# A change to a kernel

A Trainium2 kernel in raw Bass. Each change is traced through the code before it is run; then its result is given, and at the end why.

## The inputs

From the reference program:

~~~python
D_MODEL = 1024
BATCH = 1
SEQ = 256
DEPTH = 2
DN_HEADS = 8
DN_DK = 128
DN_DV = 128
DN_CONV = 4
DN_CHUNK = 64
SB_HEADS = 8
SB_DH = 64
SB_BLOCK = 128
D_FF = 3584
N_EXPERTS = 8
TOP_K = 2
MOE_BLOCK = 128
EPS = 1e-6
N_DENSE = (DEPTH + 1) // 2
N_MOE = DEPTH // 2
N_BRANCH = 2
DN_QK = DN_HEADS * DN_DK
DN_V = DN_HEADS * DN_DV
SB_W = SB_HEADS * SB_DH
_WIDTHS = (2 * DN_QK + DN_V, DN_V, DN_HEADS, DN_HEADS, SB_W, SB_W, SB_W, N_BRANCH * D_MODEL)
IN_COLS = sum(_WIDTHS)
SPLIT_AT = tuple(int(s) for s in np.cumsum(_WIDTHS)[:-1])
DEPTH_2 = 1
N_MEM = 256
SSD_D_INNER = D_MODEL
SSD_HEAD_DIM = 64
SSD_HEADS = SSD_D_INNER // SSD_HEAD_DIM
SSD_GROUPS = 4
SSD_HEADS_PER_GROUP = SSD_HEADS // SSD_GROUPS
SSD_STATE = 128
SSD_CONV = 4
SSD_CHUNK = 128
SSD_CONV_DIM = SSD_D_INNER + 2 * SSD_GROUPS * SSD_STATE
DIL_PAIRS = ((128, 1), (512, 4), (2048, 16))
DIL_HEADS_PER_GROUP = 4
DIL_HEAD_DIM = 64
DIL_HEADS = len(DIL_PAIRS) * DIL_HEADS_PER_GROUP
MEM_HEADS = 4
OFF_Z = 0
def setup_inputs(seed=0):
    out = dict(first_inputs(seed))
    for name, value in second_inputs(seed + 1).items():
        if name != "x":
            out[name + "_2"] = value
    return out
def setup_inputs(seed=0):
    import zlib
    import numpy as np
    out = dict(_drawn_inputs(seed))
    spreads = {}
    factors = {'dn_out_norm': 2.702,
     'router_b': 3.534,
     'dil_q_norm_w_2': 5.625,
     'dil_k_norm_w_2': 4.982,
     'mem_norm_w_2': 5.187,
     'mem_q_norm_w_2': 7.384,
     'mem_k_norm_w_2': 6.007,
     'ssd_conv_b_2': 8.0,
     'ssd_d_2': 8.0,
     'ssd_norm_w_2': 5.355,
     'norm_ffn_w_2': 3.814}
    for name, (base, spread) in spreads.items():
        noise = np.random.default_rng([zlib.crc32(name.encode()), seed]).standard_normal(out[name].shape)
        drawn = base * np.exp(spread * noise) if base else spread * noise
        out[name] = __import__('jax').numpy.asarray(drawn.astype(out[name].dtype))
    for name, factor in factors.items():
        out[name] = (out[name] * factor).astype(out[name].dtype)
    return out
~~~

## The kernel

This version passes the check below. Parts that the changes do not touch are left out, as marked.

~~~python
from contextlib import ExitStack
import numpy as np
import concourse.bass as bass
from concourse import mybir
F32 = mybir.dt.float32
U32 = mybir.dt.uint32
I32 = mybir.dt.int32
F32R = mybir.dt.float32r
ALU = mybir.AluOpType
ACT = mybir.ActivationFunctionType
AX = mybir.AxisListType
P = 128
T = 256
TT = T // P
D = 1024
KC = D // P
EPS = 1e-6
NEG = -1.0e30
R = 3
# ... lines 20 to 25 left out
NE = 8
# ... lines 27 to 44 left out
NK = 128
# ... lines 46 to 105 left out
class Kern:
# ... lines 107 to 117 left out
        self.ps = ctx.enter_context(nc.psum_tensor("psum_all", [P, 8, 512], F32))
# ... lines 119 to 132 left out
    def issue(self, sp, upto):
        upto = min(upto, len(self.value))
        for name, g0, n, loads, each in self.groups:
            lo, hi = max(self.issued, g0), min(upto, g0 + n)
# ... lines 137 to 174 left out
    def signals(self, n):
        return [next(self.sems) for _ in range(n)]
# ... lines 177 to 193 left out
def half(ps, b):
    return ps[:, b // 2, (b % 2) * T:(b % 2) * T + T]
# ... lines 196 to 204 left out
        self.squared, self.summed, self.mean, self.root, self.inverse, self.normed, self.ready, self.made, self.split = signals
# ... lines 206 to 242 left out
def project(k, name, src, norm, parts, h, dest, ahead=R, conv=None, extra=None):
    H = 2
    HALF = SLOT // 2
    with ExitStack() as ctx:
# ... lines 247 to 253 left out
        with k.stage(name) as st:
            block = st.block
            nm.begin(st.signals(9), half(k.ps, 12))
            high_made, low_made, copied, scaled, step, convolved, done = st.signals(7)
# ... lines 258 to 278 left out
            def _(pe):
                nm.sums(pe)
                for i, (g, blk) in enumerate(panels):
                    if i >= R:
                        pe.wait_ge(copied, i - R + 1)
                    hi = high[:, i % H].rearrange("p (c n) -> p c n", c=KC)
                    lo = k.low[:, g % R].rearrange("p (c n) -> p c n", c=KC)
# ... lines 286 to 373 left out
def place_rows(ps, rows, p0=0):
# ... lines 375 to 386 left out
def prologue(k):
    a = k.a
    with ExitStack() as ctx:
# ... lines 390 to 392 left out
        with k.stage("prologue") as st:
            block = st.block
            in_tables, in_rows, in_x, rows_zero, turned, moved, exp_a = st.signals(7)
# ... lines 396 to 465 left out
class ModulationSums:
# ... lines 467 to 492 left out
    def units(self, dve, s):
        if s + 1 >= len(self.upto):
            return
        for u in range(self.upto[s], self.upto[s + 1]):
            dve.wait_ge(self.arrived[u % self.n_buf], 16 * (u // self.n_buf + 1))
            for e in range(2):
                self.chunk(dve, u // 4, 2 * (u % 4) + e, self.buf[:, u % self.n_buf, e])
# ... lines 500 to 550 left out
def rms(k, name, src, out, scale, shift=None, upto=0):
    with ExitStack() as ctx:
        sq = k.sb(f"sq_{name}", [P, KC, T], ctx=ctx)
        rs = k.sb(f"rs_{name}", [P, T], ctx=ctx)
        with k.stage(name) as st:
            block = st.block
            squared, summed, mean, root, chain, done = st.signals(6)
# ... lines 558 to 629 left out
def delta_heads(k, l, gcol, grow, bcol, brow):
    n, ia, w, rows = DNH, 2 * l, k.wba[:, l], 16
    x = k.proj[:, Q0:Q0 + 16]
    with ExitStack() as ctx:
# ... lines 634 to 640 left out
        with k.stage(f"delta_heads{l}") as st:
            block = st.block
            projected, biased, act_chain, logged, dve_chain, sums, turned, turned_out, spread, moved, has_beta, cleared = st.signals(12)
            squared, summed, mean, root, inverse, unit_spread, unit = st.signals(7)
# ... lines 645 to 735 left out
def delta_rule(k, l):
    H = DNH
    SYS = [(c, hh) for c in range(TT) for hh in (0, 4)]
    with ExitStack() as ctx:
# ... lines 740 to 754 left out
        with k.stage(f"delta_products{l}") as st:
            block = st.block
            turned, taken, multiplied, spread, decayed, chain, facs, facs_e, in_level, ends, parted = st.signals(11)
# ... lines 758 to 819 left out
        with k.stage(f"delta_inverse{l}") as st:
            block = st.block
            masked, right, copied, both, updated = st.signals(5)
# ... lines 823 to 953 left out
    with ExitStack() as ctx:
        sq = k.sb(f"sq_out{l}", [P, 8, T], ctx=ctx)
        rs = k.sb(f"rs_out{l}", [P, T], ctx=ctx)
        with k.stage(f"delta_norm{l}") as st:
            block = st.block
            squared, summed, mean, root, inverse, spreaded, weighed, done = st.signals(8)
# ... lines 960 to 994 left out
def to_tokens(k, name, blk0, n, out):
    with k.stage(name) as st:
        turned, moved = st.signals(2)
# ... lines 998 to 1012 left out
class StickBreaking:
    W = T + P
    H = SBH
# ... lines 1016 to 1115 left out
def branches(k, name, parts, gates, wout, gate, ahead=R, H=2):
# ... lines 1117 to 1121 left out
    with ExitStack() as ctx:
# ... lines 1123 to 1134 left out
        with k.stage(name) as st:
            block = st.block
            opened, made, taken, chain, source_made, source_split, high_made, low_made, merged_made, merged_split = st.signals(10)
# ... lines 1138 to 1316 left out
class DenseSwiglu:
# ... lines 1318 to 1323 left out
    def bound(self, pe, first):
        for b in range(4):
            mm = pe.matmul(self.k.ps[:, 4 + b, :], self.zero[:, 0:P], self.zero[:], start=first, stop=not first,
                           skip_group_check=True)
        return mm
    def products(self, pe, it):
# ... lines 1330 to 1343 left out
        for j in range(4):
            pe.wait_ge(self.hidden, it * 4 + (j + 2))
            for d in range(KC):
                mm = pe.matmul(self.acc[d], w2[:, j, d * P:(d + 1) * P], self.hid[:, j], start=False, stop=False,
                               skip_group_check=True)
# ... lines 1349 to 1377 left out
def ffn(k, norm, gate):
    F = FF // 512
    HALF = SLOT // 2
    with ExitStack() as ctx:
# ... lines 1382 to 1390 left out
        with k.stage("ffn") as st:
# ... lines 1392 to 1394 left out
            zeroed, high_made, low_made, silued, gated, hid_made, hid_split, out_done, added = st.signals(9)
# ... lines 1396 to 1423 left out
            def _(pe):
# ... lines 1425 to 1432 left out
                def up(u):
                    for h in range(2):
                        if u > 0:
                            pe.wait_ge(gated, 2 * (u - 1) + h + 1)
                        for q in range(2):
                            pe.wait_ge(low_made, count(q, h, u))
                            hi, lo = (t[:, q, h].rearrange("p (c n) -> p c n", c=KC) for t in (high, low))
# ... lines 1440 to 1447 left out
                def down(u):
                    for h in range(2):
                        pe.wait_ge(low_made, count(2, h, u))
                        pe.wait_ge(hid_split, 2 * u + h + 1)
                        hi, lo = (t[:, 2, h].rearrange("p (b n) -> p b n", b=2) for t in (high, low))
                        for j in range(2):
                            for d in range(KC):
                                for w, x in ((hi, hid_high), (hi, hid_low), (lo, hid_high)):
                                    mm = pe.matmul(acc[d], w[:, j, d * P:(d + 1) * P], x[:, u % 2, 2 * h + j], start=False, stop=False,
                                                   skip_group_check=True)
# ... lines 1458 to 1544 left out
def moe(k, gate, weight, gathered, scatter, largest):
    F = FF // 512
    rounds = NE * F
    with ExitStack() as ctx:
# ... lines 1549 to 1555 left out
        with k.stage("moe") as st:
            block = st.block
            zeroed, out_done, added, w1_used, w3_used, down_used, *dense = st.signals(10)
            silued, hidden, turned, turned_high, copied, out_moved, tokens_high, tokens_in = st.signals(8)
            high_made, low_made = st.signals(R), st.signals(R)
# ... lines 1561 to 1613 left out
            def _(pe):
# ... lines 1615 to 1620 left out
                with pe.If(tokens <= P):
                    def up(e, f):
# ... lines 1623 to 1625 left out
                        for q in range(2):
                            pe.wait_ge((silued, hidden)[q], it + 1)
                            hi = high[:, q].rearrange("p (c n) -> p c n", c=KC)
                            lo = k.low[:, q].rearrange("p (c n) -> p c n", c=KC)
                            for c in range(KC):
                                if c % 4 == 0:
                                    pe.wait_ge(low_made[q], it * 2 + (c // 4 + 1))
# ... lines 1633 to 1637 left out
                    def turn(e, f):
                        it = e * F + f
                        pe.wait_ge(hidden, it + 2)
                        pe.wait_ge(copied, it + 1)
# ... lines 1642 to 1644 left out
                    def down(e, f):
                        it = e * F + f
                        pe.wait_ge(copied, it + 2)
                        if f == 0:
                            pe.wait_ge(out_moved, e + 1)
                        hi = high[:, 2].rearrange("p (b n) -> p b n", b=4)
                        lo = k.low[:, 2].rearrange("p (b n) -> p b n", b=4)
                        for j in range(4):
                            if j % 2 == 0:
                                pe.wait_ge(low_made[2], it * 2 + (j // 2 + 1))
# ... lines 1655 to 1675 left out
            def _(act):
# ... lines 1677 to 1679 left out
                with act.If(tokens <= P):
                    act.sem_inc(silued, 1)
                    act.sem_inc(out_moved, 1)
                    def split(q, it):
                        for h in range(2):
                            act.wait_ge(k.moe_in[q][h], it * 16 + (16 * F + 16))
                            act.activation(high[:, q, h * HALF:(h + 1) * HALF], k.ring[:, q, h * HALF:(h + 1) * HALF],
                                           ACT.Copy).then_inc(high_made[q], 1)
# ... lines 1688 to 1718 left out
            def _(dve):
                tokens = dve.value_load(largest[0:1, 0:1], min_val=0, max_val=T)
                dve.sem_inc(down_used, 4)
                with dve.If(tokens > P):
                    dve.sem_inc(mlp.hidden, 1)
                    over(dve, lambda e, it: mlp.gates(dve, e, it))
                with dve.If(tokens <= P):
                    dve.sem_inc(hidden, 1)
                    dve.sem_inc(turned, 1)
                    dve.sem_inc(copied, 1)
                    def split(q, it):
                        for h in range(2):
                            part = slice(h * HALF, (h + 1) * HALF)
                            dve.wait_ge(high_made[q], it * 2 + (h + 1))
                            dve.tensor_tensor(k.low[:, q, part], k.ring[:, q, part], high[:, q, part].bitcast(F32),
                                              ALU.subtract).then_inc(low_made[q], 1)
# ... lines 1735 to 1739 left out
                    def turned_part(it):
                        dve.wait_ge(turned_high, it + 1)
                        dve.tensor_tensor(turned_l[:], k.ps[:, 2, :].rearrange("p (j t) -> p j t", j=4), turned_h[:].bitcast(F32),
                                          ALU.subtract).then_inc(copied, 1)
# ... lines 1744 to 1760 left out
def router(k, weight, gathered, scatter, largest):
    with ExitStack() as ctx:
# ... lines 1763 to 1769 left out
        chosen = k.sb("token_chosen", [P, TT, NE], ctx=ctx)
# ... lines 1771 to 1776 left out
        with k.stage("router") as st:
            block = st.block
            scored, chain, apart, exped, weighed, turned, turned_out, spread, moved = st.signals(9)
# ... lines 1780 to 1806 left out
            def _(dve):
# ... lines 1808 to 1814 left out
                dve.tensor_tensor(pr[:, :, 1], top[:, :, 1], top[:, :, 0], ALU.subtract).then_inc(apart, 1)
                dve.wait_ge(exped, 1)
# ... lines 1817 to 1822 left out
                dve.tensor_tensor(wt[:], wt[:], w2[:], ALU.add).then_inc(weighed, 1)
# ... lines 1824 to 1828 left out
            def _(act):
                act.wait_ge(apart, 1)
                act.activation(pr[:, :, 1], pr[:, :, 1], ACT.Exp).then_inc(exped, 1)
# ... lines 1832 to 1834 left out
                act.activation(weight[:], place_rows(k.ps, P)[:, 8:16], ACT.Copy).then_inc(moved, 1)
        with k.stage("dispatch") as st:
            block = st.block
            ranked, chain, selected, rows_turned, rows_moved, weights_turned, bank_free, filled, moved = st.signals(9)
# ... lines 1839 to 1842 left out
            def _(pe):
# ... lines 1844 to 1847 left out
                pe.matmul(k.ps[:, 0, 2 * NE:3 * NE], k.ones, chosen[:, 1], start=False, stop=True).then_inc(ranked, 1)
# ... lines 1849 to 1858 left out
                for c in range(KC):
# ... lines 1860 to 1862 left out
                    if c > 1:
                        pe.wait_ge(moved, c - 1)
# ... lines 1865 to 1871 left out
            def _(dve):
                link = Chain(dve, chain)
                dve.wait_ge(ranked, 1)
# ... lines 1875 to 1883 left out
            def _(act):
# ... lines 1885 to 1889 left out
                for c in range(KC):
                    b = 6 if c % 2 == 0 else 2
                    act.wait_ge(filled, c + 1)
                    act.activation(gathered[:, :, c * P:(c + 1) * P], k.ps[:, b:b + 2, :].rearrange("p b (e s) -> p (b e) s", e=4), ACT.Copy).then_inc(moved, 1)
def memory_keys(k, mk, mv):
    with ExitStack() as ctx:
        mt = k.sb("memT", [P, KC, T], ctx=ctx)
        with ExitStack() as c2:
            rows = k.sb("mem_rows", [P, TT, D], ctx=c2)
            with k.stage("memory_load") as st:
                block = st.block
                in_mem, turned, moved = st.signals(3)
# ... lines 1902 to 1915 left out
                def _(act):
                    act.wait_ge(turned, 1)
                    act.activation(mt[:], place_rows(k.ps, P)[:, 0:KC], ACT.Copy).then_inc(moved, 1)
# ... lines 1919 to 1921 left out
        with k.stage("memory_k_move") as st:
            moved, = st.signals(1)
# ... lines 1924 to 1927 left out
            def _(act):
                act.activation(mk[:], k.proj[:, 0:6], ACT.Copy).then_inc(moved, 1)
        to_tokens(k, "memory_turn", 6, 6, mv)
def memory_unit(k, name, b0, w):
# ... lines 1932 to 1939 left out
    with ExitStack() as ctx:
# ... lines 1941 to 1943 left out
        with k.stage(name) as st:
            block = st.block
            squared, summed, mean, root, inverse, spreaded, done, paired = st.signals(8)
# ... lines 1947 to 1957 left out
            def _(pe):
# ... lines 1959 to 1961 left out
                mm.then_inc(summed, 1)
                pe.wait_ge(paired, 1)
                pe.wait_ge(inverse, 1)
                for b in range(6):
                    pe.matmul(half(k.ps, 8 + b), spread(b), rs[0:MH], start=True, stop=True).then_inc(spreaded, 1)
            @block.vector
            def _(dve):
                dve.wait_ge(summed, 1)
                dve.tensor_scalar(rs[0:MH], k.ps[0:MH, 0, 0:T], 1.0 / MD, EPS, ALU.mult, ALU.add).then_inc(mean, 1)
                dve.wait_ge(root, 1)
                dve.reciprocal(rs[0:MH], rs[0:MH]).then_inc(inverse, 1)
                for b in range(6):
# ... lines 1974 to 1976 left out
                    dve.scalar_tensor_tensor(x, x, k.col(w, b % 3, 1), half(k.ps, 8 + b), ALU.mult, ALU.mult).then_inc(done, 1)
def ssd(k):
    W = T + P
    with ExitStack() as ctx:
# ... lines 1981 to 1986 left out
        with k.stage("ssd_products") as st:
            block = st.block
            turned, multiplied, moved = st.signals(3)
# ... lines 1990 to 2003 left out
            def _(dve):
                dve.wait_ge(turned, 1)
                for i in range(TT):
                    src = place_rows(k.ps, P)[:, 0:8, i * P:(i + 1) * P].rearrange("p b (h e) -> p b h e", h=2)
                    dt = dtcol[:, i].rearrange("p (b h) -> p b h", b=8).unsqueeze(3).to_broadcast([P, 8, 2, 64])
                    dve.tensor_tensor(xdt[:, i].rearrange("p (b h e) -> p b h e", b=8, h=2), src, dt, ALU.mult).then_inc(moved, 1)
            @block.scalar
            def _(act):
                act.wait_ge(multiplied, 1)
                act.activation(cb[:], k.ps[:, 4:8, 0:W], ACT.Copy).then_inc(moved, 1)
        dec = k.sb("ssd_decay", [P, 4, W], ctx=ctx)
        with k.stage("ssd_heads") as st:
            block = st.block
            spread, placed, exped, chain, weights, out_ready, out_taken, opened = st.signals(8)
            H = SSH
# ... lines 2019 to 2022 left out
            def _(pe):
# ... lines 2024 to 2027 left out
                def mix(h):
# ... lines 2029 to 2034 left out
                    pe.matmul(o[:, P:T], xdt[:, 1, 64 * h:64 * h + 64], dec[:, h % 4, T:W], start=False, stop=True, skip_group_check=True).then_inc(out_ready, 1)
# ... lines 2036 to 2041 left out
            def _(dve):
                def place(h):
# ... lines 2044 to 2048 left out
                    dve.scalar_tensor_tensor(d[:, 0:P], r[:, 0:P], a0, k.neg_le, ALU.subtract, ALU.add).then_inc(placed, 1)
                    dve.tensor_scalar(d[:, P:T], r[:, P:T], a0, None, ALU.subtract).then_inc(placed, 1)
                    dve.scalar_tensor_tensor(d[:, T:W], r[:, P:T], a1, k.neg_le, ALU.subtract, ALU.add).then_inc(placed, 1)
                def times(h):
                    dve.wait_ge(exped, h + 1)
                    dve.tensor_tensor(dec[:, h % 4], dec[:, h % 4], cb[:, h // 4], ALU.mult).then_inc(weights, 1)
                def take(b):
                    dve.wait_ge(out_ready, 2 * b + 2)
                    dve.scalar_tensor_tensor(k.o[:, b], k.proj[:, XS0 + b], k.col("ssd_d", b, 1), k.ps[:, 4 + b % 2, 0:T],
                                             ALU.mult, ALU.add).then_inc(out_taken, 1)
# ... lines 2059 to 2066 left out
            def _(act):
                for h in range(H):
                    act.wait_ge(placed, 3 * h + 3)
                    act.activation(dec[:, h % 4], dec[:, h % 4], ACT.Exp).then_inc(exped, 1)
# ... lines 2071 to 2079 left out
def second_norms(k, masks, parts):
# ... lines 2081 to 2090 left out
    with ExitStack() as ctx:
# ... lines 2092 to 2102 left out
        with k.stage("second_norms") as st:
            block = st.block
            in_pos, in_masks, pos_f, positions, chain, angled, sined = st.signals(7)
# ... lines 2106 to 2136 left out
            def _(pe):
# ... lines 2138 to 2168 left out
                for b in range(4):
                    spread_mem(b, half(k.ps, (14, 15, 0, 1)[b])).then_inc(mem_spread, 1)
# ... lines 2171 to 2173 left out
                for b in range(4, 6):
                    spread_mem(b, half(k.ps, 2 + b - 4)).then_inc(mem_spread, 1)
                for g in range(SSG):
                    pe.matmul(half(k.ps, 4 + g), k.ident[:, SSD + g:SSD + g + 1].to_broadcast([P, P]), rs[:], start=True, stop=True).then_inc(ssd_spread, 1)
            @block.vector
            def _(dve):
                link = Chain(dve, chain)
# ... lines 2181 to 2187 left out
                link(dve.tensor_scalar(turn[:], turn[:], ROUND, None, ALU.add))
                link(dve.tensor_scalar(turn[:], turn[:], ROUND, None, ALU.subtract))
                for c in (PI_1, PI_2, PI_3):
                    link(dve.scalar_tensor_tensor(ang[:], turn[:], -c, ang[:], ALU.mult, ALU.add))
                dve.wait_ge(cleared, 1)
                for r0, n, bank, summed, count in ((DIL, 24, 0, dil_summed, 64), (SSD, SSG, 1, ssd_summed, 2 * P), (MEM, MH, 2, mem_summed, MD)):
                    dve.wait_ge(summed, 1)
                    dve.tensor_scalar(rs[r0:r0 + n], k.ps[r0:r0 + n, bank, 0:T], 1.0 / count, EPS, ALU.mult, ALU.add).then_inc(mean, 1)
                link(dve.tensor_scalar(sn[:], ang[:], PI_MAX, -PI_MAX, ALU.min, ALU.max))
                link(dve.tensor_scalar(cs[:], ang[:], float(np.pi / 2), None, ALU.add))
# ... lines 2198 to 2214 left out
                for b in range(4):
                    dve.wait_ge(mem_spread, b // 2 * 2 + 2)
                    unit_mem(b, half(k.ps, (14, 15, 0, 1)[b]))
                dve.wait_ge(sined, 2)
                for m in range(2):
# ... lines 2220 to 2224 left out
                    link(dve.tensor_tensor(y, y, tmp[:], ALU.add))
                for b in range(4, 6):
                    dve.wait_ge(mem_spread, 6)
                    unit_mem(b, half(k.ps, 2 + b - 4))
                dve.wait_ge(gated, 2)
                for b in range(8):
                    if b % 4 == 0:
                        dve.wait_ge(ssd_spread, b // 2 + 2)
                    dve.scalar_tensor_tensor(o[:, b], o[:, b], k.col("ssd_norm_2", b, 1), half(k.ps, 4 + b // 2), ALU.mult, ALU.mult).then_inc(ssd_done, 1)
class SoftmaxItems:
# ... lines 2235 to 2243 left out
    def begin(self, signals):
        (self.scored, self.taken, self.maxed, self.exped, self.chain, self.normed, self.turned, self.moved, self.mixed) = signals
        self.n_chain = 0
    def link(self, dve, ins):
        ins.then_inc(self.chain, 1)
        self.n_chain += 1
        dve.wait_ge(self.chain, self.n_chain)
# ... lines 2251 to 2254 left out
    def turn(self, pe, n):
        pe.wait_ge(self.normed, n + 1)
        if n:
            pe.wait_ge(self.moved, n)
# ... lines 2259 to 2261 left out
    def mix(self, pe, n):
        pe.wait_ge(self.moved, n + 1)
        self.mix_product(pe, n, self.pt).then_inc(self.mixed, 1)
    def largest(self, dve, n):
# ... lines 2266 to 2271 left out
        else:
            ins = dve.scalar_tensor_tensor(s[:, 0:w], self.scores[:, 0:w], self.scale, self.mask(n), ALU.mult, ALU.add)
# ... lines 2274 to 2278 left out
    def norm(self, dve, n):
        dve.wait_ge(self.exped, n + 1)
# ... lines 2281 to 2283 left out
        dve.tensor_scalar(s, s, r, None, ALU.mult).then_inc(self.normed, 1)
    def exp(self, act, n):
        act.wait_ge(self.maxed, n + 1)
        s = self.sc[:, n % 2, 0:self.width(n)]
        act.activation(s, s, ACT.Exp, bias=self.stats[:, 1, n % 2:n % 2 + 1], accum_out=self.stats[:, 2, n % 2:n % 2 + 1]).then_inc(self.exped, 1)
    def move(self, act, n):
# ... lines 2290 to 2292 left out
        act.activation(self.pt[:, 0:self.width(n)], self.turned_out[:, 0:self.width(n)], ACT.Copy).then_inc(self.moved, 1)
def attentions(k, mk, mv):
    with ExitStack() as ctx:
# ... lines 2296 to 2310 left out
        def mix(pe, n, pt):
            j, i = n // 2, n % 2
            r0 = 64 * (j % 2)
            out = half(k.ps, 12 + j // 2)[r0:r0 + 64, i * P:(i + 1) * P]
            for g in range(3):
                for kt in range(i + 1):
                    b = g * (i + 1) + kt
                    c0 = 64 * (4 * g + j)
                    mm = pe.matmul(out, vt[:, kt, c0:c0 + 64], pt[:, b * P:(b + 1) * P], start=(b == 0), stop=(b == 3 * (i + 1) - 1),
                                   skip_group_check=True)
# ... lines 2321 to 2323 left out
        def memory_score(pe, n, ps):
            pair, h, i = n // 4, n // 2 % 2, n % 2
            for m, (b, _, _, _) in enumerate(memory_pieces(n)):
# ... lines 2327 to 2329 left out
        def memory_mix(pe, n, pt):
            pair, h, i = n // 4, n // 2 % 2, n % 2
            for b, r0, nr, c0 in memory_pieces(n):
                out = half(k.ps, MEM_OUT[b])[r0:r0 + nr, i * P:(i + 1) * P]
                c = MD * (2 * pair + h) + c0
                for kt in range(2):
                    mm = pe.matmul(out, mv[:, kt, c:c + nr], pt[:, kt * P:(kt + 1) * P], start=(kt == 0), stop=(kt == 1),
                                   skip_group_check=True)
# ... lines 2338 to 2343 left out
        with k.stage("attentions") as st:
# ... lines 2345 to 2384 left out
            def _(act):
# ... lines 2386 to 2389 left out
                def take(pair):
                    act.wait_ge(mem.mixed, 4 * pair + 4)
                    for b in range(3):
                        act.activation(k.o[:, 10 + 3 * pair + b], half(k.ps, MEM_OUT[b]), ACT.Copy).then_inc(taken_out, 1)
# ... lines 2394 to 2414 left out
                for j in range(2):
                    act.activation(k.o[:, 8 + j], half(k.ps, 12 + j), ACT.Copy).then_inc(taken_out, 1)
PEER_RAW, PEER_HIGH, QUAD = 6, 3, 4
EXP_AT = 74
class PeerMemory:
    def __init__(self, k, ctx):
        self.k = k
        grid_at = -(-k.nc.sbuf_base // 32) * 32
        self.qt = k.nc.alloc_sbuf_tensor_at("peer_q", [P, 2 * PH, T], F32, offset=grid_at + 48 * 1024)
        project(k, "peer_queries", k.xT, (k.col("norm_ffn_2", 0, 8), None), [("peer_query", 4, 0)], k.h, self.qt, ahead=0)
        self.grid = k.sb("pair_grid", [P, NK, T], ctx=ctx)
        self.lists = k.sb("peer_lists", [P, 2, T], ctx=ctx)
        self.i2_minus = k.sb("peer_second_list", [P, T], F32R, ctx=ctx)
        self.ident, self.ones, self.iota = (k.sb(f"peer_{n}", [P, P], F32R, ctx=ctx) for n in ("ident", "ones", "iota"))
        def units(name, first, n, dt, shape=None):
            return k.nc.alloc_sbuf_tensor_at(name, shape or [P, n, D], dt, offset=k.ring_at + first * 4096)
# ... lines 2431 to 2438 stand in the diff
        self.coef_high = units("peer_coef_high", PEER_RAW + PEER_HIGH, 1, F32R, [P, 4, T])
        self.coef_low = units("peer_coef_low", PEER_RAW + PEER_HIGH + 1, 1, F32R, [P, 4, T])
        self.rows = k.nc.alloc_sbuf_tensor_at("out_rows", [P, TT, D], F32, offset=k.h_at)
        self.at = grid_at + 64 * 1024
        self.kn = self.place("peer_keys", [P, 2 * PH, P])
        self.kt = self.place("peer_keysT", [P, 2 * PH, NK])
        self.sc = self.place("peer_scores", [P, TT, 2 * PH, NK])
        self.at = grid_at + 104 * 1024
        self.v = self.place("peer_best", [P, TT, 2 * PH, TOPK])
        self.ix = self.place("peer_best_ix", [P, TT, 2 * PH, TOPK], U32)
        self.ixf = self.place("peer_best_ixf", [P, TT, 2 * PH, TOPK])
        self.top = self.place("peer_top", [P, TT, PH, TOPK])
        self.pos = self.place("peer_pos", [P, TT, PH, TOPK], U32)
        self.pa = self.place("peer_pos_a", [P, TT, PH, TOPK], U32)
# ... lines 2453 to 2458 left out
    def place(self, name, shape, dt=F32):
        t = self.k.nc.alloc_sbuf_tensor_at(name, shape, dt, offset=self.at)
        self.at += 4 * int(np.prod(shape[1:]))
        return t
    def load(self, sp, n):
        src = self.k.a["peer_down"][n] if n < NK else self.k.a["peer_up"][n - NK]
        sp.dma_start(self.raw[:, n % PEER_RAW], src).then_inc(self.k.experts_in[n % PEER_RAW], 16)
def loaded_units(n):
    return 16 * (n // PEER_RAW + 1)
def peer_scores(k, m):
    H = PH
    qt, kn, kt, sc = m.qt, m.kn, m.kt, m.sc
    with k.stage("peer_scores") as st:
        block = st.block
        in_keys, turned, moved, scored, scores_out, h_made, h_split = st.signals(7)
# ... lines 2474 to 2477 left out
        def _(sp):
            sp.dma_start(kn[:], k.a["peer_sub_keys_2"][0].rearrange("h c k d -> k (h c) d")).then_inc(in_keys, 16)
            for n in range(PEER_RAW):
# ... lines 2481 to 2484 left out
        def _(pe):
# ... lines 2486 to 2489 left out
            pe.wait_ge(moved, 1)
# ... lines 2491 to 2495 left out
        def _(act):
            act.activation(m.h_high[:], k.h, ACT.Copy).then_inc(h_made, 1)
            act.wait_ge(turned, 1)
            act.activation(kt[:], four(0), ACT.Copy).then_inc(moved, 1)
            for i in range(TT):
                act.wait_ge(scored, i + 1)
                act.activation(sc[:, i], four(4 * (1 - i)), ACT.Copy).then_inc(scores_out, 1)
        @block.vector
        def _(dve):
            dve.wait_ge(h_made, 1)
            dve.tensor_tensor(m.h_low[:], k.h, m.h_high[:].bitcast(F32), ALU.subtract).then_inc(h_split, 1)
            for dst, src, scale in ((m.ident, k.ident, 1.0), (m.ones, k.ones, 1.0), (m.iota, k.iota, 1.0 / P)):
                dve.tensor_scalar(dst[:], src, scale, None, ALU.mult).then_inc(h_split, 1)
def peer_values(k, m):
    H = PH
    v, ix, ixf, top, pos, pa, pf, key, stat, cand, hot = m.v, m.ix, m.ixf, m.top, m.pos, m.pa, m.pf, m.key, m.stat, m.cand, m.hot
    TURN_AT = 17 * PEER_RAW
# ... lines 2513 to 2519 stand in the diff
        @block.sync
        def _(sp):
            for n in range(PEER_RAW, NK + PEER_RAW):
                sp.wait_ge(summed, n - PEER_RAW + 1)
                m.load(sp, n)
# ... lines 2525 to 2535 stand in the diff
            with pe.Fori(0, TURN_AT // PEER_RAW) as it:
                for s in range(PEER_RAW):
                    product(pe, s, it)
            pe.wait_ge(chosen, 4)
            for n, src in enumerate((key[:, 0], key[:, 1], top[:])):
                for i in range(TT):
                    mm = pe.transpose(half(k.ps, 8 + n)[:, i * P:(i + 1) * P], src[:, i].rearrange("p h r -> p (h r)"), k.ident)
            mm.then_inc(turned, 1)
            for n in range(TURN_AT, NK):
# ... lines 2545 to 2551 stand in the diff
            for n in range(PEER_HIGH):
                high(n)
            for n in range(NK):
                if n == SCORES_END:
                    act.wait_ge(ranked, 1)
                if n == TURN_AT:
                    act.wait_ge(turned, 1)
                    act.activation(m.lists[:, 0], half(k.ps, 8), ACT.Copy).then_inc(moved, 1)
# ... lines 2560 to 2568 stand in the diff
        @block.vector
        def _(dve):
            link = Chain(dve, chain)
            def low(n):
# ... lines 2573 to 2578 stand in the diff
                link(dve.match_replace(src, vals[:, 0:8], src, -3.0e38))
                link(dve.max(vals[:, 8:16], src))
                link(dve.max_index(idx[:, 8:16], vals[:, 8:16], src))
            def rows(n):
                i, b = divmod(n, 2 * H)
                top16(m.sc[:, i, b], v[:, i, b], ix[:, i, b])
            def pairs(n):
                i, h = divmod(n, H)
                c = cand[:, h % 2]
                link(dve.tensor_tensor(c, col_bc(v[:, i, 2 * h], TOPK), row_bc(v[:, i, 2 * h + 1], TOPK), ALU.add))
                top16(c.rearrange("p a b -> p (a b)"), top[:, i, h], pos[:, i, h])
            flat = top[:].rearrange("p i h r -> p (i h) r")
            total = stat[:].rearrange("p i h -> p (i h)")
            f = hot[:].rearrange("p h r a -> p (h r) a")
# ... lines 2593 to 2597 left out
            def lift():
                link(dve.tensor_copy(stat[:], top[:, :, :, 0]))
                dve.tensor_tensor(flat, flat, col_bc(total, TOPK), ALU.subtract).then_inc(apart, 1)
            def norm():
                dve.wait_ge(exped, 1)
                link(dve.tensor_reduce(total, flat, AX.X, ALU.add))
                link(dve.reciprocal(stat[:], stat[:]))
                dve.tensor_tensor(flat, flat, col_bc(total, TOPK), ALU.mult).then_inc(normed, 1)
            def mark(n):
                side, i = divmod(n, TT)
                dve.wait_ge(chosen, n)
                link(dve.tensor_tensor(f, col_bc(pf[:, side, i].rearrange("p h r -> p (h r)"), TOPK), row_bc(k.iota[:, 0:TOPK], H * TOPK), ALU.is_equal))
            def take(n):
                side, i = divmod(n, TT)
                keys = ixf[:, i].rearrange("p (h c) r -> p h c r", c=2)[:, :, side, :].unsqueeze(2).to_broadcast([P, H, TOPK, TOPK])
                link(dve.tensor_tensor(hot[:], hot[:], keys, ALU.mult))
# ... lines 2614 to 2620 stand in the diff
                if n == 40:
                    dve.tensor_copy(ixf[:], ix[:]).then_inc(ranked, 1)
                    dve.wait_ge(ranked, 1)
                if 41 <= n < 73 and n % 2 == 1:
                    pairs((n - 41) // 2)
                if n == 73:
                    lift()
                if n == 74:
                    places()
                if n == EXP_AT + 2:
                    norm()
                if 77 <= n < 101:
                    if (n - 77) % 6 == 0:
                        mark((n - 77) // 6)
                    if (n - 77) % 6 == 2:
# ... lines 2636 to 2641 stand in the diff
    with k.stage("peer_grid") as st:
        block = st.block
        apart, squared, made_first, made_second, multiplied, weighed = st.signals(6)
        @block.gpsimd
        def _(pool):
            st.clear_last(pool)
        @block.scalar
        def _(act):
            def square(n):
                act.wait_ge(apart, n + 1)
                if n >= 4:
                    act.wait_ge(made_second, n - 3)
                act.activation(m.apart[:, n % 4], k.ps[:, 4 + n % 4, :], ACT.Square).then_inc(squared, 1)
            square(0)
            for n in range(N):
# ... lines 2657 to 2661 left out
                act.activation(m.second[:, n % 4].rearrange("p q j -> p (q j)"), m.apart[:, n % 4], ACT.Relu, bias=1.0,
                               scale=-1.0).then_inc(made_second, 1)
        @block.vector
        def _(dve):
# ... lines 2666 to 2673 left out
            for n in range(N):
# ... lines 2675 to 2677 left out
                z = m.grid[:, :, n * QUAD:(n + 1) * QUAD]
                dve.tensor_tensor(z, z, k.ps[:, n % 4, :].rearrange("p (q j) -> p j q", q=QUAD), ALU.mult).then_inc(weighed, 1)
        @block.tensor
        def _(pe):
            def distance(n):
# ... lines 2683 to 2685 left out
                pe.matmul(out, m.ident[:], col_bc(m.i2_minus[:, n * QUAD:(n + 1) * QUAD], NK), start=True, stop=False)
                pe.matmul(out, m.ones[:], row_bc(m.iota[:], QUAD), start=False, stop=True).then_inc(apart, 1)
# ... lines 2688 to 2690 left out
            for n in range(N):
# ... lines 2692 to 2697 left out
                for q in range(QUAD):
                    mm = pe.matmul(k.ps[:, n % 4, q * NK:(q + 1) * NK], m.first[:, n % 4, q], m.second[:, n % 4, q], start=True, stop=True)
                mm.then_inc(multiplied, 1)
def peer_mix(k, m, out):
    with ExitStack() as ctx:
        zrow = k.sb("zero_row", [1, P], ctx=ctx)
        with k.stage("peer_mix") as st:
            block = st.block
            zeroed, coef_high, coef_low, high_made, low_made, summed, out_done, moved, stored = st.signals(9)
# ... lines 2707 to 2713 left out
            def _(sp):
                for n in range(NK + PEER_RAW, 2 * NK):
                    sp.wait_ge(summed, n - NK - PEER_RAW + 1)
                    m.load(sp, n)
                for i in range(TT):
                    for d in range(2):
                        sp.wait_ge(moved, 2 * i + d + 1)
                        sp.dma_start(out[0, i * P:(i + 1) * P, d * 512:(d + 1) * 512], m.rows[:, i, d * 512:(d + 1) * 512]).then_inc(stored, 16)
                sp.wait_ge(stored, 16 * 2 * TT)
            def bound(pe, first):
                for b in range(4):
                    mm = pe.matmul(k.ps[:, 4 + b, :], zrow[:], k.ones[0:1, 0:1].to_broadcast([1, 512]), start=first, stop=not first,
                                   skip_group_check=True)
                return mm
            @block.tensor
            def _(pe):
                pe.wait_ge(zeroed, 1)
                bound(pe, True)
                for i in range(TT):
                    for c in range(KC):
                        pe.matmul(acc(i, c // 4)[:, (c % 4) * P:(c % 4 + 1) * P], k.xT[:, c, i * P:(i + 1) * P], k.ident,
                                  start=False, stop=False, skip_group_check=True)
                def unit(s, it):
                    n = it * 12 + s
                    pe.wait_ge(coef_low, n + 1)
                    pe.wait_ge(low_made, n + 1)
                    hi, lo = m.high[:, (NK + s) % PEER_HIGH], m.low[:, (NK + s) % PEER_RAW]
                    for i in range(TT):
                        ch = m.coef_high[:, s % 4, i * P:(i + 1) * P]
                        cl = m.coef_low[:, s % 4, i * P:(i + 1) * P]
                        for x, w in ((ch, hi), (ch, lo), (cl, hi)):
                            for d in range(2):
                                mm = pe.matmul(acc(i, d), x, w[:, d * 512:(d + 1) * 512], start=False, stop=False, skip_group_check=True)
                    mm.then_inc(summed, 1)
                with pe.Fori(0, NK // 12) as it:
                    for s in range(12):
                        unit(s, it)
                for s in range(NK % 12):
                    unit(s, NK // 12)
                bound(pe, False).then_inc(out_done, 1)
            @block.scalar
            def _(act):
                def high(n):
                    act.wait_ge(k.experts_in[(NK + n) % PEER_RAW], loaded_units(NK + n))
                    act.activation(m.high[:, (NK + n) % PEER_HIGH], m.raw[:, (NK + n) % PEER_RAW], ACT.Copy).then_inc(high_made, 1)
                def coef(n):
                    act.activation(m.coef_high[:, n % 4:n % 4 + 1], m.grid[:, n:n + 1], ACT.Copy).then_inc(coef_high, 1)
                for n in range(NK):
                    if n >= PEER_HIGH:
                        act.wait_ge(summed, n - PEER_HIGH + 1)
# ... lines 2764 to 2766 left out
                for i in range(TT):
                    for d in range(2):
                        act.activation(m.rows[:, i, d * 512:(d + 1) * 512], acc(i, d), ACT.Copy).then_inc(moved, 1)
            @block.vector
            def _(dve):
                for n in range(NK):
                    dve.wait_ge(coef_high, n + 1)
                    if n >= 4:
                        dve.wait_ge(summed, n - 3)
                    dve.tensor_tensor(m.coef_low[:, n % 4:n % 4 + 1], m.grid[:, n:n + 1], m.coef_high[:, n % 4:n % 4 + 1].bitcast(F32),
                                      ALU.subtract).then_inc(coef_low, 1)
                    dve.wait_ge(high_made, n + 1)
                    dve.tensor_tensor(m.low[:, (NK + n) % PEER_RAW], m.raw[:, (NK + n) % PEER_RAW], m.high[:, (NK + n) % PEER_HIGH].bitcast(F32),
                                      ALU.subtract).then_inc(low_made, 1)
def setup(k):
    a = k.a
    ring_at = -(-k.nc.sbuf_base // 32) * 32
    k.ring_at = ring_at
    k.ring = k.sb("weight_ring", [P, R, SLOT])
    k.low = k.nc.alloc_sbuf_tensor_at("weight_ring_low", [P, R, SLOT], F32R, offset=ring_at)
    k.xT = k.sb("residual", [P, KC, T])[:]
    k.h_at = -(-k.nc.sbuf_base // 32) * 32
# ... lines 2789 to 2924 left out
~~~

## The check

Each version is built for the chip and then run in the instruction-level simulator with its race detector on. The run must end, and the outputs must be finite and agree with the reference within bounds. A version can fail by a data race, a semaphore race, a deadlock, NaN or inf, wrong values, a read of memory that it has not written, or a refusal by the build. The simulator fills memory that was never written with NaN and refuses most reads of bytes that still belong to an earlier tile. The race detector takes semaphore waits and drains, with what follows from them, as order. Queue order serves between TensorE's matmuls and transposes, except in the row-tile case below; on another engine it does not order a compute instruction's write after an earlier compute instruction's read, whatever the distance. It also counts as data races, when nothing orders them, two engines on one PSUM bank and 32-partition quadrant, reads included; two matmuls from different row tiles of one tiling mode into one bank and quadrant; and two Pool instructions in which different Q7 cores both read or both write the same 16 partitions, the cores being counted from each operand's start partition. A wait on an engine's compute instruction covers its earlier compute instructions. Most reads of SBUF or PSUM bytes last written under another tensor's name are refused, padding included.

## Change 1, to the kernel above

~~~diff
--- before.py
+++ after.py
@@ -2431,8 +2431,9 @@
         self.raw = units("expert_rows", 0, PEER_RAW, F32)
         self.low = units("expert_rows_low", 0, PEER_RAW, F32R)
         self.high = units("expert_rows_high", PEER_RAW, PEER_HIGH, F32R)
-        self.h_high = units("peer_h_high", PEER_RAW + PEER_HIGH, 2, F32R, [P, KC, T])
-        self.h_low = k.nc.alloc_sbuf_tensor_at("peer_h_low", [P, KC, T], F32R, offset=k.h_at)
+        high_at = k.ring_at + (PEER_RAW + PEER_HIGH) * 4096
+        self.h_both = k.nc.alloc_sbuf_tensor_at("peer_h_both", [P, 2, (k.h_at - high_at) // 4], F32R, offset=high_at)
+        self.h_high, self.h_low = (self.h_both[:, n, 0:KC * T].rearrange("p (c t) -> p c t", c=KC) for n in range(2))
         self.first = units("peer_first", PEER_RAW, 2, F32, [P, 4, QUAD, NK])
         self.second = units("peer_second", PEER_RAW + 2, 2, F32, [P, 4, QUAD, NK])
         self.apart = units("peer_apart", PEER_RAW + 4, 2, F32, [P, 4, QUAD * NK])
@@ -2513,7 +2514,7 @@
     SCORES_END, LATE = 96 - 16, 104
     with k.stage("peer_values") as st:
         block = st.block
-        high_made, low_made, summed, gelued, chain, ranked, apart, exped, normed, chosen, turned, moved = st.signals(12)
+        high_made, low_made, summed, copied, joined, gelued, chain, ranked, apart, exped, normed, chosen, turned, moved = st.signals(14)
         @block.gpsimd
         def _(pool):
             st.clear_last(pool)
@@ -2525,11 +2526,11 @@
         def product(pe, s, it):
             n = it * PEER_RAW + s
             pe.wait_ge(low_made, n + 1)
-            pe.wait_ge(gelued, n + 1)
+            pe.wait_ge(joined, n + 1)
             for c in range(KC):
                 hi, lo = m.high[:, s % PEER_HIGH, c * P:(c + 1) * P], m.low[:, s, c * P:(c + 1) * P]
-                for q, (w, x) in enumerate(((hi, m.h_high), (hi, m.h_low), (lo, m.h_high))):
-                    mm = pe.matmul(half(k.ps, 2 * (s % 3)), w, x[:, c], start=(c == 0 and q == 0), stop=(c == KC - 1 and q == 2))
+                pe.matmul(k.ps[:, s % 3, :], hi, m.h_both[:, :, c * T:(c + 1) * T], start=(c == 0), stop=False, skip_group_check=True)
+                mm = pe.matmul(k.ps[:, s % 3, 0:T], lo, m.h_high[:, c], start=False, stop=(c == KC - 1), skip_group_check=True)
             mm.then_inc(summed, 1)
         @block.tensor
         def _(pe):
@@ -2545,7 +2546,6 @@
                 product(pe, n % PEER_RAW, n // PEER_RAW)
         @block.scalar
         def _(act):
-            act.sem_inc(gelued, 3)
             def high(n):
                 act.wait_ge(k.experts_in[n % PEER_RAW], loaded_units(n))
                 act.activation(m.high[:, n % PEER_HIGH], m.raw[:, n % PEER_RAW], ACT.Copy).then_inc(high_made, 1)
@@ -2560,9 +2560,11 @@
                     act.activation(m.lists[:, 1], half(k.ps, 10), ACT.Copy).then_inc(moved, 1)
                     act.activation(m.i2_minus[:], half(k.ps, 9), ACT.Copy, scale=-1.0).then_inc(moved, 1)
                 act.wait_ge(summed, n + 1)
+                act.activation(m.grid[:, n:n + 1], k.ps[:, n % 3, T:2 * T].unsqueeze(1), ACT.Copy).then_inc(copied, 1)
                 if n + PEER_HIGH < NK:
                     high(n + PEER_HIGH)
-                act.activation(m.grid[:, n:n + 1], half(k.ps, 2 * (n % 3)).unsqueeze(1), ACT.Gelu).then_inc(gelued, 1)
+                act.wait_ge(joined, n + 4)
+                act.activation(m.grid[:, n:n + 1], m.grid[:, n:n + 1], ACT.Gelu).then_inc(gelued, 1)
                 if n == EXP_AT:
                     act.wait_ge(apart, 1)
                     act.activation(top[:], top[:], ACT.Exp).then_inc(exped, 1)
@@ -2573,6 +2575,9 @@
                 dve.wait_ge(high_made, n + 1)
                 dve.tensor_tensor(m.low[:, n % PEER_RAW], m.raw[:, n % PEER_RAW], m.high[:, n % PEER_HIGH].bitcast(F32),
                                   ALU.subtract).then_inc(low_made, 1)
+            def join(n):
+                dve.wait_ge(copied, n + 1)
+                dve.tensor_tensor(m.grid[:, n], m.grid[:, n], k.ps[:, n % 3, 0:T], ALU.add).then_inc(joined, 1)
             def top16(src, vals, idx):
                 link(dve.max(vals[:, 0:8], src))
                 link(dve.max_index(idx[:, 0:8], vals[:, 0:8], src))
@@ -2614,7 +2619,10 @@
             def gather(n):
                 side, i = divmod(n, TT)
                 dve.tensor_reduce(key[:, side, i].rearrange("p h r -> p (h r)"), f, AX.X, ALU.add).then_inc(chosen, 1)
+            dve.sem_inc(joined, 3)
             for n in range(NK):
+                if n >= PEER_HIGH:
+                    join(n - PEER_HIGH)
                 low(n)
                 if n < 40 and n % 5 < 4:
                     rows(n // 5 * 4 + n % 5)
@@ -2636,6 +2644,8 @@
                         take((n - 77) // 6)
                     if (n - 77) % 6 == 4:
                         gather((n - 77) // 6)
+            for n in range(NK - PEER_HIGH, NK):
+                join(n)
 def peer_grid(k, m):
     N = T // QUAD
     i1, g = m.lists[:, 0], m.lists[:, 1]
~~~

### Trace

1. The diff in order.
- `PeerMemory`: `h_high` and `h_low` become views of one F32R tensor `h_both` at `ring_at + 9*4096`, whose row pitch is `(k.h_at - high_at)//4` elements.
- `peer_values` signals: 12 become 14, with `copied` and `joined` new.
- `product`: waits on `joined` instead of `gelued`. Three 256-column matmuls per chunk become one of 512 columns over bank `s % 3` and one of 256 columns over its first half.
- Scalar: `sem_inc(gelued, 3)` goes. A copy of columns T:2T into `m.grid[:, n]` comes, then `high(n+3)`, then a wait for `joined >= n+4`, then Gelu in place.
- Vector: `join(n)` is defined, `sem_inc(joined, 3)` is added, `join(n-3)` runs at the head of trip n, and the last three joins follow the loop.

2. Does the second row of `h_both` start where `h_low` used to be? Row 0 begins at `high_at`, and row 1 at `high_at + 4*((h_at-high_at)//4)`. Both addresses are 32-byte aligned, so this is exactly `h_at`. Row 0 covers 8192 bytes, the same two units as before. The reserved span also crosses `residual` and what follows h, but only `0:KC*T` of each row is touched. The bytes are written in `peer_scores` by `act.activation(m.h_high[:], k.h, ...)` and by the Vector subtraction into `m.h_low[:]`. Both go through views of `h_both`, so the matmul reads them under the name that wrote them. The subtraction reads `k.h` in place as before, element on element. This closes.

3. Are the matmul operands legal? The moving operand is `h_both[:, :, c*T:(c+1)*T]`, [128, 2, 256], which is 512 columns. The output `k.ps[:, s % 3, :]` is 512 fp32, 2048 bytes, one bank. The Trainium skill's PSUM page allows one bank per matmul. Partition comes from dim 0 alone. `peer_mix` already runs 512 columns with F32R weights. The output is written flat as [128, 512] against a 2x256 input with equal counts. How the builder compares the two is not printed, so this stays a small doubt.

4. Are the sums right? At c=0, `start=True` clears the bits of the full bank and overwrites all 512 columns. The `lo` matmul then adds onto 0:T, where the bits are set. Chunks 1 to 7 add onto both halves. The result is hi·h_high + lo·h_high in 0:T and hi·h_low in T:2T. The copy takes the second half and `join` adds the first, so the total equals the old three products. `stop` never names T:2T, but the PSUM page says the last-matmul flag has no observable effect, and the group check is skipped. The values hold.

5. Do banks collide? `join(n)` waits for `copied >= n+1`, so the Scalar read of bank n%3 has completed before Vector reads it. `product(n)` waits for `joined >= n+1`. With the initial 3, that needs n-2 joins, so join(n-3) is done, and it was the last user of bank n%3. For n=0,1,2 the initial 3 suffices. For n=50, 51 is needed: 48 joins, up to join(47), and 47%3 = 50%3 = 2. The turns use `half` 8 to 10, banks 4 and 5. No conflict is found. The Gelu reads `m.grid[:, n]` after `joined >= n+4`, that is n+1 joins, which includes join(n). That orders it after the Vector write, and that write is after `copied`. All increments of `joined` come from Vector, so no semaphore race shows.

6. Do the ring slots keep their protection? `high(n+3)` is still issued after `summed >= n+1`, and `low(n)` after `high_made >= n+1`. The copy of n is now issued before `high(n+3)`. This closes.

7. Can the Scalar and Vector queues progress together in plain trips? Scalar trip n stops at `joined >= n+4`, that is at join(n). Vector issues join(n) at the head of its trip n+3. To get there Vector must finish trips n+1 and n+2. `low(n+2)` needs `high_made >= n+3`, and high(n+2) was issued in Scalar trip n-1, before the stop.
- First trips: high(0..2) precede the loop; Vector runs low(0), low(1), low(2), then join(0) needs `copied >= 1`. Scalar gives that after `summed >= 1`, which needs only low(0). Scalar issues high(3) before its stop, so low(3) follows.
- Last trips: join(125..127) come after the loop, and Scalar's waits for 129 to 131 are met.

So Vector must be able to finish trips n+1 and n+2 with nothing that Scalar issues after its stop in trip n. The waits of the softmax work have to be tested against that.

8. Is there any such wait? In Vector, `lift()` runs at n=73 and increments `apart`. `places()` at n=74 has left-out lines. At `if n == EXP_AT + 2:` Vector runs `norm()`, whose first line is `dve.wait_ge(exped, 1)`. `EXP_AT = 74`, so this is in trip 76.
`exped` is incremented only here in Scalar trip 74:
`if n == EXP_AT: act.wait_ge(apart, 1); act.activation(top[:], top[:], ACT.Exp).then_inc(exped, 1)`.
That block stands after the new `act.wait_ge(joined, n + 4)`, so Scalar first needs `joined >= 78`.

9. Count `joined` when Vector reaches `norm()`. The initial increment gives 3. Trips 3 to 76 issued join(0) to join(73), which is 74 joins. The value is 77. join(74), which brings 78, is at the head of trip 77, behind `norm()` in the same Vector queue. Scalar therefore waits for 78 and has not issued the Exp, while Vector waits for `exped >= 1` and has not issued join(74).

10. Could anything else release it? `joined` is incremented by `sem_inc(joined, 3)` and `join` only. `exped` is used by the Exp in this stage only, and `signals` hands out separate semaphores. PE gives no help: product(75) and product(76) complete if their `low` has been made, and product(77) lacks low(77). Before the change the Exp followed the Gelu of 74, which needed only `summed >= 75`, so no such cycle existed. No timing avoids this one, because both waits are fixed in program order.

11. Remaining waits. `ranked` is awaited by Scalar at n=80 and raised by Vector at n=40. `mark` waits for `chosen`, raised by Vector itself. PE waits for `chosen >= 4` after product(101). The four gathers are in trips 81, 87, 93 and 99, and trip 99 needs only join(96). Scalar's `turned` wait at n=102 comes before any need of join(102). These would all progress.

12. Weighing: layout, sums, banks and counts close, and the flat output shape in step 3 is a small doubt about the build. The certain fault is the cycle between Scalar trip 74 (`joined >= 78`) and Vector trip 76 (`exped >= 1`), met on every schedule. The forecast is a deadlock in `peer_values`.

Verdict before the run: it deadlocks (chance of passing: 3 in 100).

### Result

The version deadlocked.

~~~text
DeadlockException: Deadlock detected!
simulate(): machine quiescent with 23 timeline(s) still parked — deadlock:
  core 0 I-21618: parked on SemWait { wait: SyncWait { sync_type: semaphore, id: 102, ant_name: Some("stage0_signal2"), wait_mode: sem_ge_imm, wait_value: Some(78), wait_reg: None }, receive_overhead_ns: 0 }
  core 0 I-21831: parked on SemWait { wait: SyncWait { sync_type: semaphore, id: 101, ant_name: Some("stage0_signal1"), wait_mode: sem_ge_reg, wait_value: None, wait_reg: Some("PE_tmp_21828") }, receive_overhead_ns: 12 }
  core 0 I-22782: parked on SemWait { wait: SyncWait { sync_type: semaphore, id: 104, ant_name: Some("stage0_signal4"), wait_mode: sem_ge_imm, wait_value: Some(78), wait_reg: None }, receive_overhead_ns: 8 }
[cut]
~~~

## Trying a fix

Steps 8 to 10 found this fault. `stage0_signal4` is `joined`: I-22782 is Scalar trip 74 waiting for 78. I-21831 is PE on `low_made`; I-21618 is sync wanting `summed` at 78. Vector's `exped` wait is cut. A repair must issue Exp before Scalar's `joined` wait, keeping `norm()` in its trip.

~~~diff
--- before.py
+++ after.py
@@ -2564,9 +2564,9 @@
                 if n + PEER_HIGH < NK:
                     high(n + PEER_HIGH)
-                act.wait_ge(joined, n + 4)
-                act.activation(m.grid[:, n:n + 1], m.grid[:, n:n + 1], ACT.Gelu).then_inc(gelued, 1)
                 if n == EXP_AT:
                     act.wait_ge(apart, 1)
                     act.activation(top[:], top[:], ACT.Exp).then_inc(exped, 1)
+                act.wait_ge(joined, n + 4)
+                act.activation(m.grid[:, n:n + 1], m.grid[:, n:n + 1], ACT.Gelu).then_inc(gelued, 1)
         @block.vector
         def _(dve):
~~~

Scalar leaves trip 73 at `joined >= 77`, met by join(73) at the head of Vector trip 76, before `norm()`. In trip 74 `apart` stands since Vector trip 73, so Exp issues, `norm()` ends, and join(74) brings 78. low(76) and low(77) have their `high_made`. No count changes, and Exp still follows `apart`. What remains is a race or value fault in later trips that the deadlock hid; the recount of banks and grid rows shows none. Chance of passing: 90 in 100.

The patched version passed the check.

The pass confirms that the order of `wait_ge(joined, n + 4)` and Exp was the fault, and shows no second one; the patched version was not run on a chip. The patch cures the cycle, adds no wait and gives up nothing of the change. "A repair must issue Exp before" claims too much: `norm()` one trip later, behind join(74), would also break this cycle, untested here.

## Why change 1 failed

Two queues deadlock when each stands at a wait whose increment the other issues only behind its own wait. This rule comes from the code's program order. Before the change the waits of Scalar trip 74 ahead of the Exp were on `summed`, `experts_in` and `apart`, and none of these needed Vector to get past `norm()` in trip 76. The skill pages give the ScalarE and VectorE queues as strict FIFO, so a chip would hang too (not run).

The trace in hindsight. Steps 7 to 9 decided it: the demand on Vector's trips n+1 and n+2, the wait found in trip 76, and the count. Step 10's list of finished products agrees with the parked wait on `stage0_signal2`. Step 3's doubt about the flat 512-column output is settled, since the program reached the simulator and the patched version passed with right values. Step 8 set aside the left-out lines around `places()`; the finding does not rest on them.

To carry over. When a wait for another engine is added inside a software-pipelined loop, list every later increment that the waiting engine makes and check that the other engine needs none of them, directly or through a third engine, before the point in its queue at which it supplies the awaited count, one-off blocks at fixed trips included.
